# A change to a kernel

A Trainium2 kernel in raw Bass. Each change is traced through the code before it is run; then its result is given, and at the end why.

## The inputs

From the reference program:

~~~python
D_MODEL = 1024
BATCH = 1
SEQ = 256
DEPTH = 2
CHUNK = 64
EPS = 1e-6
SGU_BLOCK = 128
SGU_GROUPS = 8
SGU_WIDTH = D_MODEL // 2
SGU_GDIM = SGU_WIDTH // SGU_GROUPS
GDN_HEADS = 4
GDN_DK = 128
GDN_DV = 128
GDN_CONV = 4
GDN_QK = GDN_HEADS * GDN_DK
GDN_V = GDN_HEADS * GDN_DV
CONV_CH = 2 * GDN_QK + GDN_V
IN_EVEN = 2 * SGU_WIDTH + CONV_CH + GDN_V + 2 * GDN_HEADS
SPLITS_EVEN = (SGU_WIDTH, 2 * SGU_WIDTH, 2 * SGU_WIDTH + CONV_CH,
               2 * SGU_WIDTH + CONV_CH + GDN_V, 2 * SGU_WIDTH + CONV_CH + GDN_V + GDN_HEADS)
MIX_EVEN = SGU_WIDTH + GDN_V
SB_HEADS = 16
SB_DIM = D_MODEL // SB_HEADS
SB_BLOCK = 128
D_FF = 2816
N_EXPERTS = 8
TOP_K = 2
N_EVEN = (DEPTH + 1) // 2
N_ODD = DEPTH // 2
kernel_name = 'hybrid_sgu_gdn_stickbreak_moe_trunk'
~~~

The reference program's inputs, by name, type and shape:

~~~text
x: float32 [1, 256, 1024]
e_norm1: float32 [1, 1024]
e_w_in: float32 [1, 1024, 3080]
e_sgu_ln_g: float32 [1, 512]
e_sgu_ln_b: float32 [1, 512]
e_sgu_w: float32 [1, 8, 128, 128]
e_sgu_b: float32 [1, 8, 128]
e_conv_w: float32 [1, 4, 1536]
e_a_log: float32 [1, 4]
e_dt_bias: float32 [1, 4]
e_o_norm: float32 [1, 128]
e_w_out: float32 [1, 1024, 1024]
e_norm2: float32 [1, 1024]
e_ffn_w1: float32 [1, 1024, 2816]
e_ffn_w3: float32 [1, 1024, 2816]
e_ffn_w2: float32 [1, 2816, 1024]
o_norm1: float32 [1, 1024]
o_w_qkv: float32 [1, 1024, 3072]
o_w_out: float32 [1, 1024, 1024]
o_norm2: float32 [1, 1024]
o_router: float32 [1, 1024, 8]
o_moe_w1: float32 [1, 8, 1024, 2816]
o_moe_w3: float32 [1, 8, 1024, 2816]
o_moe_w2: float32 [1, 8, 2816, 1024]
final_norm: float32 [1024]
~~~

## The kernel

This version passes the check below. Parts that the changes do not touch are left out, as marked.

~~~python
import math
from contextlib import ExitStack
import concourse.bass as bass
from concourse import mybir
F32 = mybir.dt.float32
F32R = mybir.dt.float32r
I32 = mybir.dt.int32
ALU = mybir.AluOpType
ACT = mybir.ActivationFunctionType
AX = mybir.AxisListType
P = 128
EPS = 1e-6
EXP_LN = "natural_log_exp_and_others"
def trunk(nc, x, e_norm1, e_w_in, e_sgu_ln_g, e_sgu_ln_b, e_sgu_w, e_sgu_b, e_conv_w, e_a_log,
          e_dt_bias, e_o_norm, e_w_out, e_norm2, e_ffn_w1, e_ffn_w3, e_ffn_w2, o_norm1, o_w_qkv,
          o_w_out, o_norm2, o_router, o_moe_w1, o_moe_w3, o_moe_w2, final_norm, out):
    SEQ, D = x.shape[1], x.shape[2]
    TILES, DC = SEQ // P, D // P
    SGU_W = e_sgu_ln_g.shape[1]
    G = e_sgu_w.shape[1]
    GD = SGU_W // G
    H = e_a_log.shape[1]
    DK = e_o_norm.shape[1]
    KCONV = e_conv_w.shape[1]
    CONV_C = e_conv_w.shape[2] // P
    CH = 64
    NCH = SEQ // CH
    U = H * TILES
    SB_H, SB_D = 16, 64
    FF = e_ffn_w1.shape[2]
    FC = FF // P
    NE = o_router.shape[2]
    CW = 256
    SLOTS = P
    NB = SEQ // SLOTS
    NK = NB * NE
# ... lines 37 to 40 left out
    R_EVEN, RING, SPLITS = 5, 11, 3
    N_IN, N_OUT, N_QKV = 12, D // CW, 3 * D // CW
    N_QK = 2 * D // CW
    FG = FF // CW
    PER = 3 * FG
    A_OUT, A_FFN = N_IN, N_IN + N_OUT
    A_QKV = A_FFN + PER
# ... lines 48 to 55 left out
    ITEM = {at_up(g, half): ("up", g, half) for g in range(FG) for half in range(2)}
    ITEM.update({at_down(g): ("down", g, 0) for g in range(FG)})
    assert sorted(ITEM) == list(range(PER))
    ALL_PARTS, HEAD, REST = range(PER), range(2), range(2, PER)
# ... lines 60 to 79 left out
    with ExitStack() as ctx:
        def sb(name, shape, dt=F32, stack=ctx):
            return stack.enter_context(nc.sbuf_tensor(name, shape, dt))
        def sem(name):
            return ctx.enter_context(nc.semaphore(name))
# ... lines 85 to 88 left out
        x_hi = sb("x_hi", [P, DC, SEQ], F32R)
        x_lo = sb("x_lo", [P, DC, SEQ], F32R)
        gain = sb("gain", [P, 2, D])
        ident = sb("ident", [P, P])
        ones = sb("ones", [P, P])
# ... lines 94 to 96 left out
        before = sb("before", [P, P])
        neg_after = sb("neg_after", [P, P])
        level = sb("level", [P, LEVELS, P])
        iota = sb("iota", [P, P])
        colt = sb("colt", [P, KCONV * CONV_C + 1])
# ... lines 102 to 105 left out
        ba_hi = sb("ba_hi", [P, DC, 2 * H], F32R)
        ba_lo = sb("ba_lo", [P, DC, 2 * H], F32R)
# ... lines 108 to 116 left out
        conv_in = sb("conv_in", [P, CONV_C, KCONV - 1 + SEQ], stack=even)
        qkvT = sb("qkvT", [P, CONV_C, SEQ], stack=even)
# ... lines 119 to 122 left out
        exp_row = sb("exp_row", [P, H, TILES, P], stack=even)
# ... lines 124 to 130 left out
        ws_raw = gam
# ... lines 132 to 134 left out
        inv_x, inv_xt, inv_t = inv[:, 0], inv[:, 1], inv[:, 2]
        vb = xn[:, 0, :].rearrange("p (u n) -> p u n", u=U)
        kbe = xn[:, 1, :].rearrange("p (u n) -> p u n", u=U)
# ... lines 138 to 143 stand in the diff
        w_router = sb("w_router", [P, DC, NE])
        wr_hi = sb("wr_hi", [P, DC, NE], F32R)
        wr_lo = sb("wr_lo", [P, DC, NE], F32R)
# ... lines 147 to 158 left out
        hT_hi = sb("hT_hi", [P, 2, 2, SEQ], F32R)
        hT_lo = sb("hT_lo", [P, 2, 2, SEQ], F32R)
        sel_p = sb("sel_p", [P, TILES, SLOTS])
# ... lines 162 to 167 stand in the diff
        table = sb("table", [P, 3, TILES, NK])
        col6 = sb("col6", [P, 3, TILES, 1])
        router_end = 3 * TILES * NE * NE
# ... lines 171 to 176 stand in the diff
            return ps[:, b:b + 2, :].rearrange("p b n -> p (b n)")
        ld_ba, ld_small, ld_rows, ld_ws, ld_lng, ld_bias, ld_wr = (
            sem(n) for n in ("ld_ba", "ld_small", "ld_rows", "ld_ws", "ld_lng", "ld_bias", "ld_wr"))
        ld_x = [sem("ld_x0"), sem("ld_x1")]
        ld_gain = [sem("ld_gain0"), sem("ld_gain1")]
        ring_in = [sem(f"ring_in{i}") for i in range(RING)]
        hi_done, lo_done, piece_used = sem("hi_done"), sem("lo_done"), sem("piece_used")
        pool_own, act_own, vec_own = sem("pool_own"), sem("act_own"), sem("vec_own")
        consts_ready, pads_ready, ident_ready = sem("consts_ready"), sem("pads_ready"), sem("ident_ready")
        h_ready, rinv_ready, xn_ready, xnT_done = sem("h_ready"), sem("rinv_ready"), sem("xn_ready"), sem("xnT_done")
        xh_ready, xl_ready, yh_ready, yl_ready = sem("xh_ready"), sem("xl_ready"), sem("yh_ready"), sem("yl_ready")
        bah_ready, bal_ready, wrh_ready, wrl_ready = (
            sem(n) for n in ("bah_ready", "bal_ready", "wrh_ready", "wrl_ready"))
        act_evac, oh_hi = sem("act_evac"), sem("oh_hi")
        rows_done, colt_ready, ba_done = sem("rows_done"), sem("colt_ready"), sem("ba_done")
        wsT_done, wsT_ready = sem("wsT_done"), sem("wsT_ready")
        ba_sb, gb_act, gb_vec, g_ready = sem("ba_sb"), sem("gb_act"), sem("gb_vec"), sem("g_ready")
        conv_done, silu_even = sem("conv_done"), sem("silu_even")
# ... lines 195 to 203 left out
        sol_done, sol_u, sol_w = sem("sol_done"), sem("sol_u"), sem("sol_w")
        ws_done, vnew_ready, o_done, o_sb, st_done, st_ready = (
            sem(n) for n in ("ws_done", "vnew_ready", "o_done", "o_sb", "st_done", "st_ready"))
        row_copied, gate_ready = sem("row_copied"), sem("gate_ready")
        osq_ready, on_done, on_ready, yb_ready = sem("osq_ready"), sem("on_done"), sem("on_ready"), sem("yb_ready")
        gelu_v, ln_var, ln_rstd, v_ready, mix_done, ya_ready = (
            sem(n) for n in ("gelu_v", "ln_var", "ln_rstd", "v_ready", "mix_done", "ya_ready"))
        silu_done, act_ready, hT_done, hTh_ready, hTl_ready = (
            sem(n) for n in ("silu_done", "act_ready", "hT_done", "hTh_ready", "hTl_ready"))
        z_done, log_ready, sp_ready, w_ready, spm_ready = (
# ... lines 214 to 219 stand in the diff
            sem(n) for n in ("prep_col", "prep_done", "gather_done", "back_done", "xgh_ready", "xgl_ready", "back_ready"))
        y_act, y_vec, scat_done, scat_added = sem("y_act"), sem("y_vec"), sem("scat_done"), sem("scat_added")
        out_ready, out_sem = sem("out_ready"), sem("out_sem")
        block = ctx.enter_context(nc.Block())
        def used(eng, i, n=None):
            eng.wait_ge(piece_used, i + 1 if n is None else n * PER + (i + 1))
        def count(n, per, c):
            return c if n is None else n * per + c
        def product(pe, o, a_hi, a_lo, b_hi, b_lo, first, last):
            pe.matmul(o, a_hi, b_hi, start=first, stop=False)
            pe.matmul(o, a_hi, b_lo, start=False, stop=False)
            return pe.matmul(o, a_lo, b_hi, start=False, stop=last)
        @block.sync
        def _(sp):
# ... lines 234 to 246 left out
            def item_sources(p, w1, w3, w2):
                kind, g, half = ITEM[p]
# ... lines 249 to 298 left out
            def after(ins):
                own[0] += 1
                ins.then_inc(pool_own, 1)
                pool.wait_ge(pool_own, own[0])
# ... lines 303 to 379 left out
        def _(act):
            own = [0]
            def after(ins):
                own[0] += 1
                ins.then_inc(act_own, 1)
                act.wait_ge(act_own, own[0])
            def norm(k, transposed=True, between=None):
                for t in range(TILES):
                    if k:
                        act.wait_ge(h_ready, TILES * (k - 1) + t + 1)
                    else:
                        act.wait_ge(ld_x[t], 16)
                    after(act.activation(xn[:, t, :], h[:, t, :], ACT.Square, accum_out=stat[:, k, t:t + 1]))
                    after(act.activation(stat[:, k, 2 + t:3 + t], stat[:, k, t:t + 1], ACT.Ln, scale=1.0 / D, bias=eps_col))
                    act.activation(stat[:, k, 4 + t:5 + t], stat[:, k, 2 + t:3 + t], ACT.Exp, scale=-0.5).then_inc(rinv_ready, 1)
                if between is not None:
                    between()
                if transposed:
                    for b in range(4):
                        act.wait_ge(xnT_done, 4 * k + b + 1)
                        act.activation(x_hi[:, 2 * b:2 * b + 2, :], ps[:, b, :].rearrange("p (c n) -> p c n", c=2),
                                       ACT.Copy).then_inc(xh_ready, 1)
            def split_hi(i, n=None):
                if n is None:
                    act.wait_ge(ring_in[slots[i]], arrivals(i))
                    if i >= SPLITS:
                        used(act, i - SPLITS)
                else:
                    act.wait_ge(ring_in[slots[i]], n * PER_SLOT + arrivals(i))
                    used(act, i - SPLITS, n)
# ... lines 410 to 420 stand in the diff
            act.activation(small[:, 2, 0, :], small[:, 0, 1, :], ACT.Exp).then_inc(gb_act, 1)
            act.wait_ge(gb_vec, 1)
            after(act.activation(small[:, 5], small[:, 4], ACT.Exp, scale=-1.0))
            act.activation(small[:, 6], small[:, 5], ACT.Ln, bias=one_col).then_inc(gb_act, 1)
            act.preload_act_table(ACT.Silu)
            def copy_conv(i):
# ... lines 427 to 432 left out
                for m in range(2):
                    c = (KCONV - 1) * CONV_C + 2 * i + m
                    ins = act.activation(qkvT[:, 2 * i + m, :], ps[:, i % 4, m * SEQ:(m + 1) * SEQ], ACT.Copy,
# ... lines 436 to 455 left out
            half = H * SEQ
# ... lines 457 to 524 left out
            def ffn(tiles, first, unit0, group0, ahead, n=None, parts=ALL_PARTS, extra={}):
                def silu(g):
                    used(act, first + at_up(g, 1), n)
                    for t in range(tiles):
                        bank = 4 + (tiles * g + t) % (tiles + 1)
                        if tiles * g + t >= 1 or n is not None:
                            act.wait_ge(act_ready, count(n, FG, unit0 + tiles * (g - 1) + t + 1))
                        act.activation(silu_s[:, t, :], ps[:, bank, 0:CW], ACT.Silu).then_inc(silu_done, 1)
                def turned(g):
                    act.wait_ge(hT_done, count(n, FG, group0 + g + 1))
                    if g >= 2:
                        used(act, first + at_down(g - 2), n)
                    act.activation(hT_hi[:, g % 2, :, 0:tiles * P], ps[:, 7 if tiles == 2 else 3, 0:2 * tiles * P].rearrange(
                        "p (j n) -> p j n", j=2), ACT.Copy).then_inc(hTh_ready, 1)
                for p in parts:
                    kind, g, half = ITEM[p]
                    if kind == "up" and half == 1:
# ... lines 542 to 553 stand in the diff
            norm(2, between=lambda: split_hi(A_QKV + SPLITS - 1))
            for i in range(N_QK):
                used(act, A_QKV + i)
                src = ps[:, i % 4, :].rearrange("p (c n) -> p c n", c=2)
                if i < 4:
                    ins = act.activation(qT[:, 2 * i:2 * i + 2, :], src, ACT.Copy, scale=float(SB_D) ** -0.5)
                else:
                    ins = act.activation(kT[:, 2 * i - 8:2 * i - 6, :], src, ACT.Copy)
                ins.then_inc(act_evac, 1)
# ... lines 563 to 596 left out
            act.activation(wr_hi[:, :, :], w_router[:, :, :], ACT.Copy).then_inc(wrh_ready, 1)
# ... lines 598 to 603 left out
            act.preload_act_table(ACT.Silu)
            def evac_y(n):
# ... lines 606 to 613 stand in the diff
                def before_end():
                    if ahead:
                        evac_xg(n + 1)
                    evac_y(n)
                ffn(1, A_MOE, TILES * FG, FG, ahead, n, parts, {PER - 1: before_end})
# ... lines 619 to 635 left out
        def _(pe):
            mm = pe.matmul
            def norm_turn(k):
                if k == 0:
                    pe.wait_ge(ident_ready, 1)
                for t in range(TILES):
                    pe.wait_ge(xn_ready, TILES * k + t + 1)
                    for b in range(4):
                        for c in (2 * b, 2 * b + 1):
                            at = (c % 2) * SEQ + t * P
# ... lines 646 to 661 stand in the diff
                    last.then_inc(piece_used, 1)
            def project_N(i, bank, parts=range(TILES)):
                hi, lo = piece(i)
                for t in parts:
                    tok = slice(t * P, (t + 1) * P)
                    for c in range(DC):
                        last = product(pe, ps[:, bank, t * CW:(t + 1) * CW], x_hi[:, c, tok], x_lo[:, c, tok], hi[:, c, :],
# ... lines 669 to 693 stand in the diff
                pe.wait_ge(wsT_ready, 1)
                g = small[:, 7].rearrange("p t h -> p (t h)")
                mm(ps[:, 6, 0:U], tri_blk[:, :], g, start=True, stop=True)
                mm(ps[:, 6, U:2 * U], blk_ones[:, :], g, start=True, stop=True).then_inc(gc_done, 1)
# ... lines 698 to 701 left out
            def beta_rows():
                pe.wait_ge(gc_sb, 1)
                for u in range(U):
# ... lines 705 to 714 stand in the diff
                    beta_rows()
            pe.wait_ge(sq_ready, 1)
            pe.wait_ge(act_evac, 6)
# ... lines 718 to 794 left out
            for c in range(NCH):
                t, p0 = c // 2, (c % 2) * CH
                rows, tok = slice(p0, p0 + CH), slice(c * CH, (c + 1) * CH)
# ... lines 798 to 819 left out
            def out_rows(c):
                i = A_OUT + c // 2
                pe.wait_ge(lo_done, i + 1)
                for t in range(TILES):
                    tok = slice(t * P, (t + 1) * P)
# ... lines 825 to 833 left out
            for b in range(2):
                mm(ps[:, 2 + b, :], ones[:, :], rn[:, 2 * b:2 * b + 2, :].rearrange("p a b -> p (a b)"), start=True, stop=True)\
                    .then_inc(on_done, 1)
            for c in range(1, 4):
                out_rows(c)
# ... lines 839 to 848 stand in the diff
                        u = tiles * g + t
                        if half == 0 and (u >= nb or n is not None):
                            pe.wait_ge(act_ready, count(n, FG, unit0 + max(u - nb + 1, 0)))
# ... lines 852 to 857 stand in the diff
                def turn(g):
                    pe.wait_ge(act_ready, count(n, FG, unit0 + tiles * (g + 1)))
                    if n is not None and g == 0:
                        pe.wait_ge(back_ready, n + 1)
                    elif g:
                        pe.wait_ge(hTl_ready, count(n, FG, group0 + g))
                    for j in range(2):
                        for t in range(tiles):
                            at = (j * tiles + t) * P
                            last = pe.transpose(ps[:, t_bank, at:at + P], h_act[:, g % 2, t, j * P:(j + 1) * P], ident[:, :])
                    last.then_inc(hT_done, 1)
                def down(g):
# ... lines 870 to 872 left out
                    for j in range(2):
                        for t in range(tiles):
                            tok = slice(t * P, (t + 1) * P)
# ... lines 876 to 881 left out
                for p in parts:
                    kind, g, half = ITEM[p]
                    if kind == "up":
                        up(g, half)
                        if half == 0 and g:
# ... lines 887 to 905 stand in the diff
                if i >= 2:
                    pe.wait_ge(w_ready, i - 1)
                for b, (s, t) in enumerate(((0, 0), (1, 1), (0, 1))):
                    last = mm(ps[:, i % 2, b * P:(b + 1) * P], kT[rows, i // 2, s * P:(s + 1) * P],
                              qT[rows, i // 2, t * P:(t + 1) * P], start=True, stop=True)
                last.then_inc(z_done, 1)
# ... lines 912 to 919 left out
            def head_o(i):
                pe.wait_ge(att_ready, i + 1)
                pe.wait_ge(act_evac, 12 + N_QK + i // (CW // SB_D) + 1)
# ... lines 923 to 926 left out
                mm(o[:, 0:P], v_att[:, 0, i * SB_D:(i + 1) * SB_D], att[:, i % 2, 0:P], start=True, stop=True)
                mm(o[:, P:2 * P], v_att[:, 0, i * SB_D:(i + 1) * SB_D], att[:, i % 2, 2 * P:NZ], start=True, stop=False)
                mm(o[:, P:2 * P], v_att[:, 1, i * SB_D:(i + 1) * SB_D], att[:, i % 2, P:2 * P], start=False, stop=True)\
                    .then_inc(oh_done, 1)
# ... lines 931 to 942 stand in the diff
                    head_o(i - 2)
            pe.wait_ge(oh_ready, SB_H // 2)
# ... lines 945 to 970 stand in the diff
                for t in range(TILES):
                    last = pe.transpose(ps[0:SLOTS, 3, t * P:(t + 1) * P], sel_w[:, t, :], ident[:, :])
                last.then_inc(back_done, 1)
            def scatter(n):
# ... lines 975 to 977 left out
                for m in range(4):
                    t, hf = m // 2, m % 2
                    if m == 3:
                        pe.wait_ge(scat_added, n * 4 + 1)
# ... lines 982 to 989 stand in the diff
            way_back(0)
            with pe.Fori(0, NE - 1) as n:
                expert(n, REST, lambda: gather(n + 1))
                expert(n + 1, HEAD)
# ... lines 994 to 997 left out
            pe.wait_ge(items_ready, 1)
# ... lines 999 to 1006 left out
        def _(vec):
            own = [0]
            def after(ins):
                own[0] += 1
                ins.then_inc(vec_own, 1)
                vec.wait_ge(vec_own, own[0])
            tt, ts, stt = vec.tensor_tensor, vec.tensor_scalar, vec.scalar_tensor_tensor
# ... lines 1014 to 1017 left out
            def norm(k, last=False, between=None):
                vec.wait_ge(ld_gain[k % 2], 16 * (k // 2 + 1))
                for t in range(TILES):
                    vec.wait_ge(rinv_ready, TILES * k + t + 1)
                    stt(xn[:, t, :], h[:, t, :], stat[:, k, 4 + t:5 + t], gain[:, k % 2, :], ALU.mult, ALU.mult)\
                        .then_inc(out_ready if last else xn_ready, 1)
                if between is not None:
                    between()
                if not last:
                    for b in range(4):
                        vec.wait_ge(xh_ready, 4 * k + b + 1)
                        cs = slice(2 * b, 2 * b + 2)
                        tt(x_lo[:, cs, :], ps[:, b, :].rearrange("p (c n) -> p c n", c=2), x_hi[:, cs, :].bitcast(F32),
                           ALU.subtract).then_inc(xl_ready, 1)
            def split_lo(i, n=None):
# ... lines 1033 to 1048 stand in the diff
            after(tt(small[:, 14], ba[:, :, H:2 * H], small[:, 0, 0, :].unsqueeze(1).to_broadcast([P, TILES, H]), ALU.add))
            stt(small[:, 4], small[:, 14], -1.0, small[:, 14], ALU.mult, ALU.max).then_inc(gb_vec, 1)
            vec.wait_ge(gb_act, 1)
            after(ts(small[:, 1], small[:, 1], 1.0, None, ALU.add))
            after(vec.reciprocal(small[:, 3], small[:, 1]))
            vec.wait_ge(gb_act, 3)
            after(stt(small[:, 15], small[:, 14], 0.0, small[:, 6], ALU.max, ALU.add))
            stt(small[:, 7], small[:, 15], -1.0, small[:, 2, 0, :].unsqueeze(1).to_broadcast([P, TILES, H]),
# ... lines 1057 to 1072 stand in the diff
            after(vec.tensor_copy(small[:, 8:10].rearrange("p a t h -> p (a t h)"), ps[:, 6, 0:2 * U]))
            tt(small[:, 11], small[:, 9], small[:, 8], ALU.subtract).then_inc(gc_sb, 1)
            for i in range(3, 6):
                conv(i)
# ... lines 1077 to 1160 left out
            for c in range(NCH):
# ... lines 1162 to 1170 left out
                if c < NCH - 1:
# ... lines 1172 to 1174 left out
                    else:
                        vec.wait_ge(o_done, c + 1)
                        for hd in range(H):
                            ins = stt(state[:, hd, :], state[:, hd, :], exp_row[:, hd, t, p0 + CH - 1:p0 + CH],
# ... lines 1179 to 1199 left out
            def add_banks(banks):
                for m in range(4):
                    t, hf = m // 2, m % 2
                    cs = slice(hf * 512, (hf + 1) * 512)
                    ins = tt(h[:, t, cs], h[:, t, cs], ps[:, banks[m], :], ALU.add)
                    if hf:
                        ins.then_inc(h_ready, 1)
            def add_project(i, base, last_inc):
                used(vec, base + i)
                for t in range(TILES):
                    ins = tt(h[:, t, i * CW:(i + 1) * CW], h[:, t, i * CW:(i + 1) * CW],
# ... lines 1211 to 1218 left out
            def ffn(tiles, first, unit0, group0, ahead, n=None, parts=ALL_PARTS, extra={}):
                def multiply(g):
                    for t in range(tiles):
                        bank = 4 + (tiles * g + t) % (tiles + 1)
                        vec.wait_ge(silu_done, count(n, FG, unit0 + tiles * g + t + 1))
                        if t == 0 and g >= 2:
                            vec.wait_ge(hT_done, count(n, FG, group0 + g - 1))
                        tt(h_act[:, g % 2, t, :], silu_s[:, t, :], ps[:, bank, CW:2 * CW], ALU.mult).then_inc(act_ready, 1)
                def turned(g):
                    vec.wait_ge(hTh_ready, count(n, FG, group0 + g + 1))
                    tt(hT_lo[:, g % 2, :, 0:tiles * P], ps[:, 7 if tiles == 2 else 3, 0:2 * tiles * P].rearrange("p (j n) -> p j n", j=2),
                       hT_hi[:, g % 2, :, 0:tiles * P].bitcast(F32), ALU.subtract).then_inc(hTl_ready, 1)
                for p in parts:
                    kind, g, half = ITEM[p]
                    if kind == "up" and half == 1:
# ... lines 1234 to 1245 stand in the diff
            norm(2, between=lambda: split_lo(A_QKV + SPLITS - 1))
            for i in range(A_QKV + SPLITS, A_QKV + N_QK + SPLITS):
                split_lo(i)
            def softplus(i):
# ... lines 1250 to 1254 left out
                stt(sp_m[:, i % 2], ps[:, i % 2, 0:NZ], 0.0, lg[:, i % 2], ALU.max, ALU.add).then_inc(sp_ready, 1)
# ... lines 1256 to 1274 left out
            tt(wr_lo[:, :, :], w_router[:, :, :], wr_hi[:, :, :].bitcast(F32), ALU.subtract).then_inc(wrl_ready, 1)
            for i in range(N_OUT):
                add_project(i, A_WO, i == N_OUT - 1)
                if i < 3:
                    split_lo(A_WO + i + SPLITS)
# ... lines 1280 to 1285 stand in the diff
            other = lgf.unsqueeze(2).to_broadcast([P, TILES, NE, NE])
            mine = lgf.rearrange("p t e -> p (t e)").unsqueeze(2).to_broadcast([P, TE, NE])
            def four(a):
# ... lines 1289 to 1299 left out
            ts(r2[:, 1], r2[:, 0], 0.0, None, ALU.is_equal)
            after(ts(r2[:, 2], r2[:, 0], 1.0, None, ALU.is_equal))
            tt(r2[:, 3], r2[:, 1], r2[:, 2], ALU.add).then_inc(sel_ready, 1)
            tt(r2[:, 4], r2[:, 1], lgf, ALU.mult)
# ... lines 1304 to 1309 stand in the diff
            after(tt(r_small[:, 4], r_small[:, 3], r_small[:, 1], ALU.mult))
# ... lines 1311 to 1343 stand in the diff
                    cs = slice(4 * b, 4 * b + 4)
                    tt(x_lo[:, cs, 0:SLOTS], ps[:, 6 + b, :].rearrange("p (c n) -> p c n", c=4), x_hi[:, cs, 0:SLOTS].bitcast(F32),
                       ALU.subtract).then_inc(xgl_ready, 1)
            def evac_back(n):
                vec.wait_ge(back_done, n + 1)
                vec.tensor_copy(back[:, :, :].rearrange("p t n -> p (t n)"), ps[0:SLOTS, 3, 0:SEQ]).then_inc(back_ready, 1)
            def evac_y(n):
                used(vec, A_MOE + PER - 1, n)
                vec.tensor_copy(y_exp[:, 0:512], ps[0:SLOTS, 0, :]).then_inc(y_vec, 1)
            def add_item(n, parts=range(4)):
                for m in parts:
                    t, hf = m // 2, m % 2
                    cs = slice(hf * 512, (hf + 1) * 512)
                    vec.wait_ge(scat_done, n * 4 + (m + 1))
                    tt(h[:, t, cs], h[:, t, cs], ps[:, SCAT_BANKS[m], :], ALU.add).then_inc(scat_added, 1)
            def expert(n, ahead, parts, add_last=None):
                def before_end():
                    if ahead:
                        evac_xg(n + 1)
                    evac_y(n)
                extra = {PER - 1: before_end}
# ... lines 1365 to 1380 stand in the diff
            n_more = vec.value_load(item_i[0:1, 0, 0:1], min_val=0, max_val=7)
            with vec.If(n_more > 0):
                with vec.Fori(0, n_more) as it:
# ... lines 1384 to 1409 left out
    for i, (shape, dtype) in enumerate(_OUTS):
# ... lines 1411 to 1416 left out
~~~

## The check

Each version is built for the chip and then run in the instruction-level simulator with its race detector on. The run must end, and the outputs must be finite and agree with the reference within bounds. A version can fail by a data race, a semaphore race, a deadlock, NaN or inf, wrong values, a read of memory that it has not written, or a refusal by the build. The simulator fills memory that was never written with NaN and refuses most reads of bytes that still belong to an earlier tile.

## Change 1, to the kernel above

~~~diff
--- before.py
+++ after.py
@@ -138,6 +138,7 @@
         u_sol = rn[:, 0:H, :].rearrange("p h (t n) -> p (h t) n", t=TILES)
         w_solT = rn[:, H:2 * H, :].rearrange("p h (t n) -> p (h t) n", t=TILES)
         v_new = kbT[:, :, :].rearrange("p a b -> p (a b)").rearrange("p (t n) -> p t n", t=TILES)
+        ba_T = exp_row[0:2 * H, 0, :, :].rearrange("p t n -> p (t n)")
         oT = qkvT[:, 2 * H:3 * H, :]
         ln_g, ln_b = gain[:, 1, 0:SGU_W], gain[:, 1, SGU_W:2 * SGU_W]
         ring += [sb(f"ring{i}", [P, PIECE]) for i in range(R_EVEN, RING)]
@@ -162,6 +163,7 @@
         sel_w = sb("sel_w", [P, TILES, SLOTS])
         back = sb("back", [SLOTS, TILES, P])
         y_exp = sb("y_exp", [SLOTS, D])
+        logits_T = back[0:NE, :, :].rearrange("p t n -> p (t n)")
         logits = sb("logits", [P, TILES, NE])
         rt = y_exp[:, 0:3 * TILES * NE * NE].rearrange("p (k a b) -> p k a b", k=3, a=TILES * NE)
         r2 = sb("r2", [P, 8, TILES, NE])
@@ -171,6 +173,7 @@
         li = y_exp[0:1, router_end:router_end + 5 * NE].rearrange("p (a b) -> p a b", a=5)
         li3 = y_exp[0:1, router_end + 5 * NE:router_end + 13 * NE].rearrange("p (a b) -> p a b", a=8)
         item_f = y_exp[0:1, router_end + 13 * NE:router_end + 16 * NE].rearrange("p (a b) -> p a b", a=3)
+        counts = sb("counts", [1, NE])
         item_i = sb("item_i", [1, 3, 8], I32)
         ps = ctx.enter_context(nc.psum_tensor("ps", [P, 8, 512], F32))
         def two(b):
@@ -214,6 +217,7 @@
             sem(n) for n in ("z_done", "log_ready", "sp_ready", "w_ready", "spm_ready"))
         after_done, la_ready, att_exp, att_ready, oh_done, oh_ready = (
             sem(n) for n in ("after_done", "la_ready", "att_exp", "att_ready", "oh_done", "oh_ready"))
+        baT_ready, lgT_ready, counts_read = sem("baT_ready"), sem("lgT_ready"), sem("counts_read")
         lgt_done, r_exp, r_d, sel_ready, pos_done, table_ready, items_ready = (
             sem(n) for n in ("lgt_done", "r_exp", "r_d", "sel_ready", "pos_done", "table_ready", "items_ready"))
         prep_col, prep_done, gather_done, back_done, xgh_ready, xgl_ready, back_ready = (
@@ -410,11 +414,11 @@
                 act.activation(w_hi[i % SPLITS][:, :], ring[slots[i]][:, :], ACT.Copy).then_inc(hi_done, 1)
             act.wait_ge(vec_own, 1)
             act.preload_act_table_set(EXP_LN)
-            norm(0)
+            norm(0, between=lambda: split_hi(0))
+            split_hi(1)
             act.wait_ge(ld_ba, 16)
             act.activation(ba_hi[:, :, :], w_ba[:, :, :], ACT.Copy).then_inc(bah_ready, 1)
-            for i in range(SPLITS):
-                split_hi(i)
+            split_hi(2)
             act.wait_ge(ba_sb, 1)
             act.activation(small[:, 1], ba[:, :, 0:H], ACT.Exp, scale=-1.0).then_inc(gb_act, 1)
             act.wait_ge(ld_small, 32)
@@ -542,12 +546,12 @@
                         silu(g)
                     if kind == "up" and half == 0 and g >= 1:
                         turned(g - 1)
+                    if p == PER - 2:
+                        turned(FG - 1)
                     if p in extra:
                         extra[p]()
                     if p + SPLITS < PER + ahead:
                         split_hi(first + p + SPLITS, n)
-                    if p == PER - 2:
-                        turned(FG - 1)
             act.preload_act_table(ACT.Silu)
             ffn(TILES, A_FFN, 0, 0, SPLITS - 1)
             act.preload_act_table_set(EXP_LN)
@@ -606,8 +610,8 @@
                 used(act, A_MOE + PER - 1, n)
                 act.activation(y_exp[:, 512:D], ps[0:SLOTS, 1, :], ACT.Copy).then_inc(y_act, 1)
             def evac_xg(k):
-                act.wait_ge(gather_done, k + 1)
                 for b in range(2):
+                    act.wait_ge(gather_done, k * 2 + (b + 1))
                     act.activation(x_hi[:, 4 * b:4 * b + 4, 0:SLOTS], ps[:, 6 + b, :].rearrange("p (c n) -> p c n", c=4),
                                    ACT.Copy).then_inc(xgh_ready, 1)
             def expert(n, ahead, parts):
@@ -646,16 +650,18 @@
                             last = pe.transpose(ps[:, b, at:at + P], xn[:, t, c * P:(c + 1) * P], ident[:, :])
                         if t == TILES - 1:
                             last.then_inc(xnT_done, 1)
-            def x_columns(k):
-                pe.wait_ge(xl_ready, 4 * (k + 1))
+            def x_part(k, c):
+                if k is not None and c % 2 == 0:
+                    pe.wait_ge(xl_ready, 4 * k + c // 2 + 1)
             def piece(i, **dims):
                 pe.wait_ge(lo_done, i + 1)
                 return [w[i % SPLITS][:, :].rearrange("p (c n) -> p c n", c=DC) for w in (w_hi, w_lo)]
-            def project_T(i, bank, parts=range(2)):
+            def project_T(i, bank, parts=range(2), fresh=None):
                 hi, lo = piece(i)
                 for m in parts:
                     ms = slice(m * P, (m + 1) * P)
                     for c in range(DC):
+                        x_part(fresh, c)
                         last = product(pe, ps[:, bank, m * SEQ:(m + 1) * SEQ], hi[:, c, ms], lo[:, c, ms], x_hi[:, c, :],
                                        x_lo[:, c, :], c == 0, c == DC - 1)
                 if m == 1:
@@ -669,25 +675,24 @@
                                        lo[:, c, :], c == 0, c == DC - 1)
                 if t == TILES - 1:
                     last.then_inc(piece_used, 1)
-            def narrow(o, hi, lo):
+            def narrow(bank, hi, lo):
                 n = hi.shape[2]
+                for c in range(DC):
+                    last = product(pe, ps[0:n, bank, 0:SEQ], hi[:, c, :], lo[:, c, :], x_hi[:, c, :], x_lo[:, c, :],
+                                   c == 0, c == DC - 1)
+                return last
+            def narrow_turn(bank, zT):
+                n = zT.shape[0]
                 for t in range(TILES):
-                    tok = slice(t * P, (t + 1) * P)
-                    for c in range(DC):
-                        last = product(pe, o[:, t * n:(t + 1) * n], x_hi[:, c, tok], x_lo[:, c, tok], hi[:, c, :],
-                                       lo[:, c, :], c == 0, c == DC - 1)
+                    last = pe.transpose(ps[:, bank, t * n:(t + 1) * n], zT[:, t * P:(t + 1) * P], ident[0:n, 0:n])
                 return last
             norm_turn(0)
+            project_T(0, 0, fresh=0)
             n_rows = KCONV * CONV_C + 1
             pe.wait_ge(ld_rows, 32)
             pe.transpose(ps[:, 6, 0:n_rows], rows_raw[0:n_rows, :], ident[0:n_rows, 0:n_rows]).then_inc(rows_done, 1)
             pe.wait_ge(bal_ready, 1)
-            x_columns(0)
-            narrow(ps[:, 7], ba_hi, ba_lo).then_inc(ba_done, 1)
-            pe.wait_ge(ld_ws, 32)
-            for g in range(G):
-                last = pe.transpose(two(4)[:, g * P:(g + 1) * P], ws_raw[:, g, :], ident[:, :])
-            last.then_inc(wsT_done, 1)
+            narrow(7, ba_hi, ba_lo).then_inc(ba_done, 1)
             def decay_rows():
                 pe.wait_ge(consts_ready, 1)
                 pe.wait_ge(g_ready, 1)
@@ -705,10 +710,17 @@
                     last = mm(two(6)[:, u * P:(u + 1) * P], small[:, 3, u % TILES, u // TILES:u // TILES + 1].to_broadcast([P, P]),
                               ident[:, :], start=True, stop=True)
                 last.then_inc(row_done, 1)
-            for i in range(6):
+            for i in range(1, 6):
                 if i >= 4:
                     pe.wait_ge(act_evac, i - 3)
                 project_T(i, i % 4)
+                if i == 1:
+                    pe.wait_ge(baT_ready, 1)
+                    narrow_turn(7, ba_T).then_inc(ba_done, 1)
+                    pe.wait_ge(ld_ws, 32)
+                    for g in range(G):
+                        last = pe.transpose(two(4)[:, g * P:(g + 1) * P], ws_raw[:, g, :], ident[:, :])
+                    last.then_inc(wsT_done, 1)
                 if i == 2:
                     decay_rows()
                 if i == 4:
@@ -839,10 +851,12 @@
             for c in range(4, DC):
                 pe.wait_ge(yl_ready, c // 2)
                 out_rows(c)
-            def ffn(tiles, first, unit0, group0, x, n=None, between=None, parts=ALL_PARTS):
+            def ffn(tiles, first, unit0, group0, x, n=None, between=None, parts=ALL_PARTS, fresh=None):
                 nb, t_bank = tiles + 1, 7 if tiles == 2 else 3
                 def up(g, half):
                     i = first + at_up(g, half)
+                    if n is not None and g == 0:
+                        pe.wait_ge(xgl_ready, n * 2 + (half + 1))
                     pe.wait_ge(lo_done, count(n, PER, i + 1))
                     hi, lo = (w[i % SPLITS][:, :].rearrange("p (c n) -> p c n", c=HC) for w in (w_hi, w_lo))
                     for t in range(tiles):
@@ -852,6 +866,7 @@
                         tok = slice(t * P, (t + 1) * P)
                         for c in range(HC):
                             cc = half * HC + c
+                            x_part(fresh if g == 0 and t == 0 else None, cc)
                             last = product(pe, ps[:, 4 + u % nb, :], x[0][:, cc, tok], x[1][:, cc, tok], hi[:, c, :],
                                            lo[:, c, :], cc == 0, cc == DC - 1)
                     last.then_inc(piece_used, 1)
@@ -887,19 +902,17 @@
                             turn(g - 1)
                     else:
                         if g == FG - 1:
+                            turn(g)
                             if between is not None:
                                 between()
-                            turn(g)
                         down(g)
             norm_turn(1)
-            x_columns(1)
-            ffn(TILES, A_FFN, 0, 0, (x_hi, x_lo))
+            ffn(TILES, A_FFN, 0, 0, (x_hi, x_lo), fresh=1)
             norm_turn(2)
-            x_columns(2)
             for i in range(N_QK):
                 if i >= 4:
                     pe.wait_ge(act_evac, 12 + i - 3)
-                project_T(A_QKV + i, i % 4)
+                project_T(A_QKV + i, i % 4, fresh=2 if i == 0 else None)
             pe.wait_ge(act_evac, 12 + N_QK)
             def scores(i):
                 rows = slice((i % 2) * SB_D, (i % 2 + 1) * SB_D)
@@ -931,12 +944,12 @@
             scores(0)
             scores(1)
             for i in range(SB_H + 2):
-                if i + 2 < SB_H:
-                    scores(i + 2)
                 if i < N_QKV - N_QK:
                     if i:
                         pe.wait_ge(act_evac, 12 + N_QK + i)
                     project_N(A_QKV + N_QK + i, 2)
+                if i + 2 < SB_H:
+                    scores(i + 2)
                 if i < SB_H:
                     sums_after(i)
                 if i >= 2:
@@ -945,26 +958,31 @@
             for i in range(A_WO, A_MOE):
                 project_N(i, (i - A_WO) % 4)
             norm_turn(3)
-            x_columns(3)
             pe.wait_ge(wrl_ready, 1)
-            narrow(ps[:, 6], wr_hi, wr_lo).then_inc(lgt_done, 1)
+            pe.wait_ge(xl_ready, 4 * 4)
+            narrow(6, wr_hi, wr_lo).then_inc(lgt_done, 1)
+            pe.wait_ge(lgT_ready, 1)
+            narrow_turn(6, logits_T).then_inc(lgt_done, 1)
             pe.wait_ge(sel_ready, 1)
             o = ps[:, 7]
             mm(o[:, 0:NE], before[:, :], r2[:, 3, 0, :], start=True, stop=True)
             mm(o[:, NE:2 * NE], before[:, :], r2[:, 3, 1, :], start=True, stop=False)
-            mm(o[:, NE:2 * NE], ones[:, :], r2[:, 3, 0, :], start=False, stop=True)
+            mm(o[:, NE:2 * NE], ones[:, :], r2[:, 3, 0, :], start=False, stop=True).then_inc(pos_done, 1)
             mm(o[:, 2 * NE:3 * NE], ones[:, :], r2[:, 3, 0, :], start=True, stop=False)
             mm(o[:, 2 * NE:3 * NE], ones[:, :], r2[:, 3, 1, :], start=False, stop=True).then_inc(pos_done, 1)
             def gather(k):
-                pe.wait_ge(prep_done, k * 4 + 4)
-                if not isinstance(k, int) or k:
+                pe.wait_ge(prep_done, k * 4 + 2)
+                if isinstance(k, int):
+                    pe.wait_ge(counts_read, 1)
+                else:
                     pe.wait_ge(xgl_ready, k * 2)
                 for c in range(DC):
                     for t in range(TILES):
                         at = (c % 4) * SLOTS
                         last = mm(ps[:, 6 + c // 4, at:at + SLOTS], xn[:, t, c * P:(c + 1) * P], sel_p[:, t, :],
                                   start=(t == 0), stop=(t == TILES - 1))
-                last.then_inc(gather_done, 1)
+                    if c % 4 == 3:
+                        last.then_inc(gather_done, 1)
             def way_back(k):
                 pe.wait_ge(prep_done, k * 4 + 4)
                 pe.wait_ge(hTl_ready, k * FG + FG)
@@ -982,8 +1000,6 @@
                     mm(ps[:, SCAT_BANKS[m], :], back[:, t, :], y_exp[:, hf * 512:(hf + 1) * 512], start=True, stop=True)\
                         .then_inc(scat_done, 1)
             def expert(n, parts, following=None):
-                if parts[0] == 0:
-                    pe.wait_ge(xgl_ready, n * 2 + 2)
                 ffn(1, A_MOE, TILES * FG, FG, (x_hi, x_lo), n, following, parts)
             gather(0)
             expert(0, HEAD)
@@ -1033,16 +1049,29 @@
                 vec.wait_ge(hi_done, count(n, PER, i + 1))
                 tt(w_lo[i % SPLITS][:, :], ring[slots[i]][:, :], w_hi[i % SPLITS][:, :].bitcast(F32),
                    ALU.subtract).then_inc(lo_done, 1)
+            def conv(i):
+                vec.wait_ge(act_evac, i + 1)
+                for k in range(KCONV - 1):
+                    for c in (2 * i, 2 * i + 1):
+                        w = colt[:, k * CONV_C + c:k * CONV_C + c + 1]
+                        ins = stt(qkvT[:, c, :], conv_in[:, c, k:k + SEQ], w, qkvT[:, c, :], ALU.mult, ALU.add)
+                    if k < KCONV - 2:
+                        after(ins)
+                ins.then_inc(conv_done, 1)
             for t in range(TILES):
                 vec.wait_ge(ld_x[t], 16)
-            norm(0)
+            norm(0, between=lambda: split_lo(0))
+            split_lo(1)
             vec.wait_ge(bah_ready, 1)
             tt(ba_lo[:, :, :], w_ba[:, :, :], ba_hi[:, :, :].bitcast(F32), ALU.subtract).then_inc(bal_ready, 1)
-            for i in range(SPLITS):
-                split_lo(i)
+            split_lo(2)
             vec.wait_ge(rows_done, 1)
             vec.tensor_copy(colt[:, 0:KCONV * CONV_C + 1], ps[:, 6, 0:KCONV * CONV_C + 1]).then_inc(colt_ready, 1)
             vec.wait_ge(ba_done, 1)
+            vec.tensor_copy(ba_T, ps[0:2 * H, 7, 0:SEQ]).then_inc(baT_ready, 1)
+            conv(0)
+            split_lo(SPLITS)
+            vec.wait_ge(ba_done, 2)
             vec.tensor_copy(ba[:, :, :], ps[:, 7, 0:2 * U].rearrange("p (t n) -> p t n", t=TILES)).then_inc(ba_sb, 1)
             vec.wait_ge(ba_sb, 1)
             vec.wait_ge(ld_small, 32)
@@ -1057,16 +1086,7 @@
                 ALU.mult, ALU.mult).then_inc(g_ready, 1)
             vec.wait_ge(wsT_done, 1)
             vec.tensor_copy(wsT[:, :, :].rearrange("p g n -> p (g n)"), two(4)).then_inc(wsT_ready, 1)
-            def conv(i):
-                vec.wait_ge(act_evac, i + 1)
-                for k in range(KCONV - 1):
-                    for c in (2 * i, 2 * i + 1):
-                        w = colt[:, k * CONV_C + c:k * CONV_C + c + 1]
-                        ins = stt(qkvT[:, c, :], conv_in[:, c, k:k + SEQ], w, qkvT[:, c, :], ALU.mult, ALU.add)
-                    if k < KCONV - 2:
-                        after(ins)
-                ins.then_inc(conv_done, 1)
-            for i in range(3):
+            for i in range(1, 3):
                 conv(i)
                 split_lo(i + SPLITS)
             vec.wait_ge(gc_done, 1)
@@ -1234,12 +1254,12 @@
                         multiply(g)
                     if kind == "up" and half == 0 and g >= 1:
                         turned(g - 1)
+                    if p == PER - 2:
+                        turned(FG - 1)
                     if p in extra:
                         extra[p]()
                     if p + SPLITS < PER + ahead:
                         split_lo(first + p + SPLITS, n)
-                    if p == PER - 2:
-                        turned(FG - 1)
             ffn(TILES, A_FFN, 0, 0, SPLITS - 1)
             used(vec, A_QKV - 1)
             add_banks(range(4))
@@ -1280,6 +1300,8 @@
             norm(3)
             split_lo(A_MOE + 2)
             vec.wait_ge(lgt_done, 1)
+            vec.tensor_copy(logits_T, ps[0:NE, 6, 0:SEQ]).then_inc(lgT_ready, 1)
+            vec.wait_ge(lgt_done, 2)
             after(vec.tensor_copy(logits[:, :, :].rearrange("p t e -> p (t e)"), ps[:, 6, 0:TILES * NE]))
             TE = TILES * NE
             lgf = logits[:, :, :]
@@ -1304,6 +1326,25 @@
             after(tt(r2[:, 5], r2[:, 2], lgf, ALU.mult))
             after(tt(r2[:, 4], r2[:, 5], r2[:, 4], ALU.subtract))
             vec.tensor_reduce(r_small[:, 0], r2[:, 4], AX.X, ALU.add).then_inc(r_d, 1)
+            vec.wait_ge(sel_ready, 1)
+            vec.wait_ge(pos_done, 1)
+            place = ps[:, 7, 0:2 * NE].rearrange("p (t e) -> p t e", t=TILES)
+            for b in range(NB):
+                ks = slice(b * NE, (b + 1) * NE)
+                ts(table[:, 0, :, ks], place, float(-SLOTS * b), None, ALU.add)
+                last = vec.tensor_copy(table[:, 1, :, ks], r2[:, 3])
+            after(last)
+            vec.tensor_copy(col6[:, 0:2], table[:, 0:2, :, 0:1]).then_inc(prep_col, 1)
+            vec.wait_ge(prep_col, 1)
+            def places():
+                for t in range(TILES):
+                    ts(sel_p[:, t, :], iota[:, 0:SLOTS], col6[:, 0, t], col6[:, 1, t], ALU.is_equal, ALU.mult).then_inc(prep_done, 1)
+            def places_gated():
+                for t in range(TILES):
+                    ts(sel_w[:, t, :], iota[:, 0:SLOTS], col6[:, 0, t], col6[:, 2, t], ALU.is_equal, ALU.mult).then_inc(prep_done, 1)
+            places()
+            vec.wait_ge(pos_done, 2)
+            vec.tensor_copy(counts[0:1, :], ps[0:1, 7, 2 * NE:3 * NE]).then_inc(counts_read, 1)
             vec.wait_ge(r_exp, 1)
             after(ts(r_small[:, 2], r_small[:, 1], 1.0, None, ALU.add))
             after(vec.reciprocal(r_small[:, 3], r_small[:, 2]))
@@ -1311,33 +1352,29 @@
             for t in range(TILES):
                 after(ts(r2[:, 6, t], r2[:, 1, t], r_small[:, 3, t:t + 1], None, ALU.mult))
                 after(stt(r2[:, 7, t], r2[:, 2, t], r_small[:, 4, t:t + 1], r2[:, 6, t], ALU.mult, ALU.add))
-            vec.wait_ge(sel_ready, 1)
-            vec.wait_ge(pos_done, 1)
-            place = ps[:, 7, 0:2 * NE].rearrange("p (t e) -> p t e", t=TILES)
             for b in range(NB):
-                ks = slice(b * NE, (b + 1) * NE)
-                ts(table[:, 0, :, ks], place, float(-SLOTS * b), None, ALU.add)
-                vec.tensor_copy(table[:, 1, :, ks], r2[:, 3])
-                after(vec.tensor_copy(table[:, 2, :, ks], r2[:, 7]))
-            for b in range(1, NB):
-                after(ts(li[0:1, 0, (b - 1) * NE:b * NE], ps[0:1, 7, 2 * NE:3 * NE], float(SLOTS * b), None, ALU.is_gt))
-            after(vec.tensor_tensor_scan(li[0:1, 1, :], ones[0:1, 0:NK - NE], li[0:1, 0, :], 0.0, ALU.mult, ALU.add))
-            after(tt(li[0:1, 2, :], li[0:1, 0, :], iota[0:1, NE:NK], ALU.mult))
-            after(tt(li3[0:1], li[0:1, 1, :].unsqueeze(1).to_broadcast([1, 8, NK - NE]),
-                     iota[0:1, 1:9].unsqueeze(2).to_broadcast([1, 8, NK - NE]), ALU.is_equal))
-            after(tt(li3[0:1], li3[0:1], li[0:1, 2, :].unsqueeze(1).to_broadcast([1, 8, NK - NE]), ALU.mult))
-            after(vec.tensor_reduce(item_f[0:1, 1, :], li3[0:1], AX.X, ALU.add))
-            after(ts(item_f[0:1, 2, :], item_f[0:1, 1, :], -float(NE), 0.0, ALU.add, ALU.max))
-            after(vec.tensor_copy(item_f[0:1, 0, :], li[0:1, 1, NK - NE - 1:NK - NE].to_broadcast([1, 8])))
-            vec.tensor_copy(item_i[:, :, :], item_f).then_inc(items_ready, 1)
+                last = vec.tensor_copy(table[:, 2, :, b * NE:(b + 1) * NE], r2[:, 7])
+            after(last)
+            after(vec.tensor_copy(col6[:, 2:3], table[:, 2:3, :, 0:1]))
+            places_gated()
+            def list_items():
+                for b in range(1, NB):
+                    after(ts(li[0:1, 0, (b - 1) * NE:b * NE], counts[0:1, :], float(SLOTS * b), None, ALU.is_gt))
+                after(vec.tensor_tensor_scan(li[0:1, 1, :], ones[0:1, 0:NK - NE], li[0:1, 0, :], 0.0, ALU.mult, ALU.add))
+                after(tt(li[0:1, 2, :], li[0:1, 0, :], iota[0:1, NE:NK], ALU.mult))
+                after(tt(li3[0:1], li[0:1, 1, :].unsqueeze(1).to_broadcast([1, 8, NK - NE]),
+                         iota[0:1, 1:9].unsqueeze(2).to_broadcast([1, 8, NK - NE]), ALU.is_equal))
+                after(tt(li3[0:1], li3[0:1], li[0:1, 2, :].unsqueeze(1).to_broadcast([1, 8, NK - NE]), ALU.mult))
+                after(vec.tensor_reduce(item_f[0:1, 1, :], li3[0:1], AX.X, ALU.add))
+                after(ts(item_f[0:1, 2, :], item_f[0:1, 1, :], -float(NE), 0.0, ALU.add, ALU.max))
+                after(vec.tensor_copy(item_f[0:1, 0, :], li[0:1, 1, NK - NE - 1:NK - NE].to_broadcast([1, 8])))
+                vec.tensor_copy(item_i[:, :, :], item_f).then_inc(items_ready, 1)
             def prep(n, k):
                 vec.tensor_copy(col6[:, :, :, :], table[:, :, :, bass.ds(k, 1)]).then_inc(prep_col, 1)
                 vec.wait_ge(prep_col, n + 1)
-                if not isinstance(n, int) or n:
-                    vec.wait_ge(back_done, n)
-                for t in range(TILES):
-                    ts(sel_p[:, t, :], iota[:, 0:SLOTS], col6[:, 0, t], col6[:, 1, t], ALU.is_equal, ALU.mult).then_inc(prep_done, 1)
-                    ts(sel_w[:, t, :], iota[:, 0:SLOTS], col6[:, 0, t], col6[:, 2, t], ALU.is_equal, ALU.mult).then_inc(prep_done, 1)
+                vec.wait_ge(back_done, n)
+                places()
+                places_gated()
             def evac_xg(k):
                 for b in range(2):
                     vec.wait_ge(xgh_ready, k * 2 + (b + 1))
@@ -1365,16 +1402,16 @@
                 if add_last is not None:
                     extra[1] = add_last
                 ffn(1, A_MOE, TILES * FG, FG, ahead, n, parts, extra)
-            prep(0, 0)
             evac_xg(0)
-            expert(0, SPLITS, HEAD)
-            evac_back(0)
+            expert(0, SPLITS, HEAD, lambda: evac_back(0))
+            list_items()
             with vec.Fori(0, NE - 1) as n:
                 prep(n + 1, n + 1)
                 expert(n, SPLITS, REST)
-                expert(n + 1, SPLITS, HEAD, lambda: add_item(n, range(3)))
-                add_item(n, range(3, 4))
-                evac_back(n + 1)
+                def last_item():
+                    add_item(n)
+                    evac_back(n + 1)
+                expert(n + 1, SPLITS, HEAD, last_item)
             expert(NE - 1, 0, REST)
             add_item(NE - 1)
             vec.wait_ge(items_ready, 1)
~~~

### Trace

1. The hunks, in order.
- Views: `ba_T` = `exp_row[0:2 * H, 0]`, `logits_T` = `back[0:NE]`; new tensor `counts` [1, NE]; new semaphores `baT_ready`, `lgT_ready`, `counts_read`.
- Scalar engine start: `split_hi(0)` moves inside `norm(0)`, `split_hi(1)` and `split_hi(2)` go around the `ba_hi` copy.
- Scalar `ffn`: `turned(FG - 1)` goes before `extra` and the split. `evac_xg` waits per half, `gather_done` at 2k+1 and 2k+2.
- Tensor engine: `x_part` replaces `x_columns`; `narrow` puts its result in rows 0:n, columns 0:SEQ; `narrow_turn` transposes it back; `project_T(0, 0, fresh=0)` moves first; the `wsT` transposes move after `project_T(1)`.
- Tensor `ffn`, scores order, router, `gather`: finer waits; `pos_done` and `gather_done` count two.
- Vector start: `conv` is defined earlier; `conv(0)` and `split_lo(SPLITS)` move ahead of the `ba` copy; `ba_done` counts two.
- Vector `ffn`, router, `prep`, expert loop: reordered, with `list_items` after the first head.

2. Does `project_T(0, 0)` write bank 0 while x is still read from it? `norm_turn(0)` fills banks 0 to 3. Before c = 0, `x_part(0, 0)` waits `xl_ready` >= 1. The vector engine increments that on `tt(x_lo[:, cs, :], ps[:, b, :]...)` for b = 0, which itself waited for `xh_ready` >= 1, so both readers of bank 0 have completed. At c = 2, 4, 6 the waits are 2, 3, 4; by the end of m = 0 all of x is split. `project_T(1, 1)` comes later still. No collision there.

3. Can `piece(0)` be met? It waits `lo_done` >= 1. The scalar engine runs `split_hi(0)` in `between`, after `rinv_ready` has been incremented and before waiting `xnT_done`; the vector engine runs `split_lo(0)` after both `xn_ready` increments. Neither depends on the tensor engine, and i = 0 skips `used`. The count arrives.

4. First narrow product. After `project_T(0)`, the rows transpose goes to bank 6, then `pe.wait_ge(bal_ready, 1)` and `narrow(7, ...)`. On the vector engine, `split_lo(1)`, `ba_lo`, `split_lo(2)` match `split_hi(1)`, `ba_hi`, `split_hi(2)` on the scalar engine; i = 1, 2 are below SPLITS = 3, so no `used` wait. Shapes: stationary [128, 8], moving [128, 256], output [8, 256] fp32 = 1 KiB in one bank. One start at c = 0, one stop at c = 7. `ba_done` reaches 1.

5. The vector engine then writes `ba_T` from `ps[0:2 * H, 7, 0:SEQ]` and raises `baT_ready` to 1. The tensor engine runs `project_T(1, 1)`, whose piece needs `lo_done` >= 2 (already supplied), then `narrow_turn(7, ba_T)`: two transposes of [8, 128] into [128, 8]. The `baT_ready` wait orders this write of bank 7 after the vector read. `ba_done` reaches 2 without trouble.

6. Vector queue after `baT_ready`: `conv(0)`, then `split_lo(SPLITS)`, then `vec.wait_ge(ba_done, 2)`, then the copy with `.then_inc(ba_sb, 1)`. `conv(0)` begins with `vec.wait_ge(act_evac, 0 + 1)`. Who supplies the first `act_evac`? It marks the scalar engine's evacuation of projected pieces: `conv` reads `conv_in` and `qkvT`, and the printed write of `qkvT` stands in `copy_conv` as an `act.activation` from `ps[:, i % 4, ...]`. GpSimd is no alternative source for that evacuation; the Trainium skill's PSUM page says neither it nor DMA can touch PSUM.

7. Where is `copy_conv(0)` on the scalar queue? Its printed code runs without a gap from `split_hi` to `def copy_conv(i)`: `norm(0, ...)`, `split_hi(1)`, `ba_hi`, `split_hi(2)`, then `act.wait_ge(ba_sb, 1)`, the `small` Exp, `act.wait_ge(ld_small, 32)`, `gb_vec`, more activations, the Silu preload, and only then the definition. No call can precede it, and none of the printed instructions before it increments `act_evac`. The end of `copy_conv` is left out, but any increment there still sits behind `wait_ge(ba_sb, 1)`.

8. Values at the stop: scalar engine at `ba_sb` >= 1 with `ba_sb` = 0; vector engine at `act_evac` >= 1 with `act_evac` = 0. The only `then_inc(ba_sb, 1)` printed is the vector instruction behind `conv(0)`. Before the change, `conv(0)` sat in `for i in range(3)` after `ba_sb`, `gb_vec` and `wsT_ready`, so the scalar engine could pass. Now each waits for the other.

9. Could another engine break the cycle? The tensor engine has raised `ba_done` to 2, but the vector engine has not reached that wait. It goes on with `wsT_done` after `ld_ws`, runs `project_T(2)` with `lo_done` = 3, then stops in `decay_rows` at `g_ready`, which is behind the same vector queue. Engine queues take instructions in order, so nothing later overtakes. `split_lo(3)` is a second edge of the same kind: it needs `hi_done` >= 4, but the scalar engine's fourth split is also after `ba_sb`.

10. Remaining places. `logits_T` shares `back`: the transposes read it before `lgt_done` = 2, which the vector engine awaits long before `evac_back(0)` writes it. Bank 6 is rewritten only after `lgT_ready`.

11. `list_items` in `y_exp`: 384 + 16·8 = 512, so the lists lie in columns 384:512 of partition 0. The vector's `evac_y(0)` overwrites them later, behind the `prep_col` wait of `prep(1, 1)`, whose increment comes after the last read of the lists; the scalar half starts at 512. `counts` is written with `counts_read` before `gather(0)` reuses bank 7, and the earlier `place` reads precede it in that queue and are complete by `prep_col`. This closes.

12. `gather_done` at `2k + b + 1` agrees with two increments per gather (c = 3 and c = 7). For k = 0, `prep_done` >= 2 covers both `sel_p` tiles.

13. Weighing: the cycle between `conv(0)` and `ba_sb` is reached in the first mixer, on every schedule, before any of the router changes. The earlier accesses traced (bank 0, bank 7, `ba_T`) are ordered, so no race is seen ahead of it. The forecast is a deadlock: the vector engine would wait for `act_evac` and the scalar engine for `ba_sb` for ever.

Verdict before the run: it deadlocks (chance of passing: 3 in 100).

### Result

The version deadlocked.

~~~text
DeadlockException: Deadlock detected!
simulate(): machine quiescent with 20 timeline(s) still parked — deadlock:
  core 0 I-1045: parked on SemWait { wait: SyncWait { sync_type: semaphore, id: 199, ant_name: Some("ln_var"), wait_mode: sem_ge_imm, wait_value: Some(1), wait_reg: None }, receive_overhead_ns: 35 }
  core 0 I-1156: parked on SemWait { wait: SyncWait { sync_type: semaphore, id: 150, ant_name: Some("ba_sb"), wait_mode: sem_ge_imm, wait_value: Some(1), wait_reg: None }, receive_overhead_ns: 8 }
  core 0 I-2871: parked on SemWait { wait: SyncWait { sync_type: semaphore, id: 153, ant_name: Some("g_ready"), wait_mode: sem_ge_imm, wait_value: Some(1), wait_reg: None }, receive_overhead_ns: 12 }
  core 0 I-74: parked on SemWait { wait: SyncWait { sync_type: semaphore, id: 123, ant_name: Some("lo_done"), wait_mode: sem_ge_imm, wait_value: Some(4), wait_reg: None }, receive_overhead_ns: 0 }
  core 0 I-7728: parked on SemWait { wait: SyncWait { sync_type: semaphore, id: 143, ant_name: Some("act_evac"), wait_mode: sem_ge_imm, wait_value: Some(1), wait_reg: None }, receive_overhead_ns: 7 }
[cut]
~~~

## Trying a fix

Steps 6 to 9 found it: `act_evac` >= 1 is `conv(0)`, `ba_sb` >= 1 the scalar wait, `g_ready` `decay_rows`. The repair must put `conv(0)` and `split_lo(SPLITS)` after `ba_sb` and `gb_vec`; the later `conv` loop does. The message is cut.

~~~diff
--- before.py
+++ after.py
@@ -1070,6 +1070,4 @@
             vec.wait_ge(ba_done, 1)
             vec.tensor_copy(ba_T, ps[0:2 * H, 7, 0:SEQ]).then_inc(baT_ready, 1)
-            conv(0)
-            split_lo(SPLITS)
             vec.wait_ge(ba_done, 2)
             vec.tensor_copy(ba[:, :, :], ps[:, 7, 0:2 * U].rearrange("p (t n) -> p t n", t=TILES)).then_inc(ba_sb, 1)
@@ -1087,5 +1085,5 @@
             vec.wait_ge(wsT_done, 1)
             vec.tensor_copy(wsT[:, :, :].rearrange("p g n -> p (g n)"), two(4)).then_inc(wsT_ready, 1)
-            for i in range(1, 3):
+            for i in range(3):
                 conv(i)
                 split_lo(i + SPLITS)
~~~

The vector engine now reaches `ba_sb`, `gb_vec`, `g_ready` and `wsT_ready` before it needs `act_evac` or `hi_done` >= 4, so both cycles open. Each `conv` and each split still runs once, in the same order, so no count changes. What the deadlock hid remains the risk: the last matmuls into bank 7 can overlap the `place` reads of other columns after `pos_done` >= 1, and the expert loop is reordered. The byte ranges and counts traced there agree, so a pass is likelier. Chance of passing: 82 in 100.

The patched version failed with a data race.

~~~text
PsumBankConflict: PSUM bank conflict (core 0): DVE READ(ps) and the earlier PE WRITE(ps) both use PSUM bank 7, partitions 0-31, and nothing orders them: the earlier instruction is PE instruction #2826 and engine DVE is only synchronized with PE instructions through #2824. Two engines may not access one 2048-byte PSUM bank within the same 32-partition quadrant at the same time, reads included and whether or not their bytes overlap (here partitions 0-127 on PE and 0-127 on DVE): the bank is one single-ported RAM per partition and the hardware does not arbitrate. On trn2 the NEFF runs to completion and NRT reports TRAINIUM_NC_ERROR_TYPE_PSUM_COLLISION (NRT_EXEC_COMPLETED_WITH_ERR, code 1004), a colliding read can return corrupted data and a colliding Activation or DVE write is mostly dropped; measured for every pairing of a PE write, an Activation read or write and a DVE read or write in one block, clean across quadrants and across banks. Order the two with a semaphore wait, or put them on different banks. (neuron-cc's scheduler fences such pairs, in a pass concourse does not run; Tile 
~~~

### A second try, on top of the first

The run shows the deadlock gone; a fault that it hid now stops the version. The message, cut at its end, names a DVE read and PE write #2826 in bank 7, with DVE synchronized only through #2824. That fits `place`: change 1 raises `pos_done` after the third matmul, then two more write `o[:, 2 * NE:3 * NE]` in the same bank. `vec.wait_ge(pos_done, 1)` lets the table `ts` read columns 0:16 beside them. Disjoint columns do not help: the Trainium skill's PSUM page guards by bank and quadrant. Either `place` waits for 2, or the counts leave bank 7. Bank 6 keeps the early `place`: its logits copy completes before `sel_ready`, which the tensor engine awaits, and `gather(0)` rewrites it only after `counts_read`.

~~~diff
--- before.py
+++ after.py
@@ -969,6 +969,6 @@
             mm(o[:, NE:2 * NE], before[:, :], r2[:, 3, 1, :], start=True, stop=False)
             mm(o[:, NE:2 * NE], ones[:, :], r2[:, 3, 0, :], start=False, stop=True).then_inc(pos_done, 1)
-            mm(o[:, 2 * NE:3 * NE], ones[:, :], r2[:, 3, 0, :], start=True, stop=False)
-            mm(o[:, 2 * NE:3 * NE], ones[:, :], r2[:, 3, 1, :], start=False, stop=True).then_inc(pos_done, 1)
+            mm(ps[:, 6, 0:NE], ones[:, :], r2[:, 3, 0, :], start=True, stop=False)
+            mm(ps[:, 6, 0:NE], ones[:, :], r2[:, 3, 1, :], start=False, stop=True).then_inc(pos_done, 1)
             def gather(k):
                 pe.wait_ge(prep_done, k * 4 + 2)
@@ -1343,5 +1343,5 @@
             places()
             vec.wait_ge(pos_done, 2)
-            vec.tensor_copy(counts[0:1, :], ps[0:1, 7, 2 * NE:3 * NE]).then_inc(counts_read, 1)
+            vec.tensor_copy(counts[0:1, :], ps[0:1, 6, 0:NE]).then_inc(counts_read, 1)
             vec.wait_ge(r_exp, 1)
             after(ts(r_small[:, 2], r_small[:, 1], 1.0, None, ALU.add))
~~~

After `pos_done` >= 1 the tensor engine writes only bank 6 while `place` reads bank 7, and the counts copy still waits for 2. `gather(0)` needs `counts_read`, raised after both reads, before it touches either bank. No count changes, and the values are the same sums. The remaining risk is the reordered expert loop, whose scatter banks and parts of whose order stand in left-out lines; a further bank conflict there is possible but not indicated. Chance of passing: 80 in 100.

The patched version passed the check.

The run confirms that both faults are gone in the simulator; the patched version was not run on a chip. The patch cures them: the early `place` stays, and the counts use another bank. It gives up only the early `conv(0)` and `split_lo(SPLITS)`. The first try's "The byte ranges and counts traced there agree, so a pass is likelier" weighed the wrong thing: a bank conflict does not depend on byte ranges. Its "must" is too strong as well: the cycles would also open if the scalar engine raised the first `act_evac` and the fourth `hi_done` before its wait for `ba_sb` (not run; `copy_conv` and its calls stand partly in left-out lines).

## Why change 1 failed

The first rule, from the code and the first message: a wait whose increment comes only after an instruction queued behind that wait never ends. The Trainium skill's PSUM page calls the scalar and vector queues strict FIFO, so a chip would hang too (not run). Before the change, the place of `conv(0)` after `ba_sb` and `gb_vec` protected it.

The second rule, from the bank message and the same page: two engines may not use one PSUM bank in one quadrant at the same time, even on different columns. Before the change, the one `pos_done` increment came after the last of the five matmuls into bank 7, so `place` was read with no write there in flight. The early increment took that away; on a chip a collision raises an error and may corrupt the read (not run).

The trace in hindsight. The forecast was right about the deadlock. Steps 6 to 8 decided it. Step 9's `split_lo(3)` edge, needing `hi_done` 4, is real, and the first patch removes it too.

Step 9 is too broad in "nothing later overtakes": the tensor engine can pull LDWEIGHTS ahead of matmuls; scalar and vector queues are FIFO, which suffices.

Step 11's "This closes." is false for bank 7, as the run of the first try shows. The step ordered the reads against `gather(0)`, but not against the two matmuls that follow `pos_done` 1.

Step 7 rightly needed no left-out line for the order of the waits. The deadlock could not test steps 10 to 12; the patched version's pass agrees with steps 10 and 12, and with step 11 once the counts are in bank 6.

To carry over. When a change moves work that waits on another engine's semaphore earlier in its queue, find the increment and check that nothing before it on that engine waits, directly or through other engines, for an instruction now queued behind the moved work. When it splits a count to let a reader of PSUM start early, check that whatever another engine does after the earlier increment in that bank and quadrant is ordered after the read.
